# A change to a kernel

A Trainium2 kernel in Tile. Each change is traced through the code before it is run; then its result is given, and at the end why.

## The inputs

From the reference program:

~~~python
D_MODEL = 1024
BATCH = 1
SEQ = 128
DEPTH = 2
DEC_BATCH = 1
DEC_SEQ = 512
PAST_LEN = 128
GRID_W = 64
FNET_GROUPS = 4
FNET_GDIM = 64
FNET_WIDTH = FNET_GROUPS * FNET_GDIM
RET_HEADS = 6
RET_DK = 64
RET_DV = 64
HG_HEADS = 6
HG_DK = 64
HG_DV = 64
RET_WIDTH = RET_HEADS * RET_DV
HG_WIDTH = HG_HEADS * HG_DV
MIX_WIDTH = FNET_WIDTH + RET_WIDTH + HG_WIDTH
IN_SIZES = (FNET_WIDTH,
            RET_HEADS * RET_DK, RET_HEADS * RET_DK, RET_WIDTH, RET_WIDTH,
            HG_HEADS * HG_DK, HG_HEADS * HG_DK, HG_HEADS * HG_DK, HG_WIDTH, HG_WIDTH)
IN_WIDTH = sum(IN_SIZES)
D_FF = -(-(8 * D_MODEL) // (3 * 256)) * 256
CHUNK = 64
ROPE_BASE = 10000.0
LN_EPS = 1e-5
N_MOD = 6
ALPHA = (2 * DEPTH) ** 0.25
BETA = (8 * DEPTH) ** -0.25
kernel_name = "hybrid_fnet_retnet_hgrn2_diffusion_step"
_drawn_inputs = setup_inputs
def setup_inputs(seed: int = 0) -> dict:
    key = jax.random.key(seed)
    ks = jax.random.split(key, 17)
    f32 = jnp.float32
    def nrm(k, shape, s):
        return s * jax.random.normal(k, shape, f32)
    base_decay = np.log(-np.log(1.0 - 2.0 ** (-5.0 - np.arange(RET_HEADS))))
    return {
        "x_prompt": nrm(ks[0], (BATCH, SEQ, D_MODEL), 1.0),
        "x_sample": nrm(ks[1], (DEC_BATCH, DEC_SEQ, D_MODEL), 1.0),
        "c": nrm(ks[2], (DEC_BATCH, D_MODEL), 1.0),
        "state_ret": nrm(ks[3], (DEC_BATCH, DEPTH, 2, RET_HEADS, RET_DK, RET_DV), 0.5),
        "state_hgrn": nrm(ks[4], (DEC_BATCH, DEPTH, 2, HG_HEADS, HG_DK, HG_DV), 0.5),
        "c_ctx": nrm(ks[5], (D_MODEL,), 1.0),
        "w_mod": nrm(ks[6], (DEPTH, D_MODEL, N_MOD * D_MODEL), 0.5 * D_MODEL ** -0.5),
        "b_mod": nrm(ks[7], (DEPTH, N_MOD * D_MODEL), 0.02),
        "w_in": nrm(ks[8], (DEPTH, D_MODEL, IN_WIDTH), D_MODEL ** -0.5),
        "w_out": nrm(ks[9], (DEPTH, MIX_WIDTH, D_MODEL), BETA * MIX_WIDTH ** -0.5),
        "ret_log_decay": jnp.asarray(base_decay, f32) + nrm(ks[10], (DEPTH, 2, RET_HEADS), 0.05),
        "hg_lower_bound": nrm(ks[11], (2, DEPTH, HG_HEADS * HG_DK), 1.0),
        "ln_g": 1.0 + nrm(ks[12], (DEPTH, 2, D_MODEL), 0.02),
        "ln_b": nrm(ks[13], (DEPTH, 2, D_MODEL), 0.02),
        "w_gate": nrm(ks[14], (DEPTH, D_MODEL, D_FF), D_MODEL ** -0.5),
        "w_up": nrm(ks[15], (DEPTH, D_MODEL, D_FF), D_MODEL ** -0.5),
        "w_down": nrm(ks[16], (DEPTH, D_FF, D_MODEL), BETA * D_FF ** -0.5),
    }
def setup_inputs(seed=0):
    import zlib
    import numpy as np
    out = dict(_drawn_inputs(seed))
    spreads = {}
    factors = {'state_ret': 7.103, 'state_hgrn': 169.257}
    for name, (base, spread) in spreads.items():
        noise = np.random.default_rng([zlib.crc32(name.encode()), seed]).standard_normal(out[name].shape)
        drawn = base * np.exp(spread * noise) if base else spread * noise
        out[name] = __import__('jax').numpy.asarray(drawn.astype(out[name].dtype))
    for name, factor in factors.items():
        out[name] = (out[name] * factor).astype(out[name].dtype)
    return out
~~~

## The kernel

This version passes the check below. Parts that the changes do not touch are left out, as marked.

~~~python
from collections import deque
from contextlib import ExitStack
import concourse.bass as bass
import concourse.tile as tile
from concourse import mybir
from concourse._compat import with_exitstack
F32 = mybir.dt.float32
F32R = mybir.dt.float32r
BF16 = mybir.dt.bfloat16
U8 = mybir.dt.uint8
AF = mybir.ActivationFunctionType
ALU = mybir.AluOpType
L = 2
D = 1024
T = 640
NK = 8
NFF = 22
GROUPS = (((0, 4), (4, 4), (8, 4), (12, 4), (16, 6)), ((0, 4), (4, 4), (8, 4), (12, 4), (16, 6)))
ALPHA = float((2 * L) ** 0.25)
EPS = 1e-5
P = dict(pf=(0,), hf=0, hf4=2, vr0=1.0, vr=3.0, ew=5, lm=0, beg=12.0, dve=7.9, pace0=2.8, pace1=2.4, pace2=3.0, r=6.5, b=6.5, lev=2.4, v=6.1, hn=2.9, mixm=6.0, co=3.5, rco=4.0, rcs=3.0, norm=3.0)
HALVES = ((0, 256), (256, 384))
HH = (slice(0, 512), slice(512, 1024))
SWAP16 = [i ^ 16 for i in range(32)]
def pick(t2, p0, p1, off, dims):
    b = t2[p0:p1, 0:1]
    return bass.AP(b.tensor, b.offset + off, [list(list(b.ap)[0])] + [list(d) for d in dims])
class Slots:
    def __init__(self):
        self.rings, self.idle, self.held, self.size, self.n = {}, {}, {}, {}, 0
    def add(self, pool, kind, size, n, own=False):
        for i in range(n):
            self.rings[self.n] = (pool.ring(size, name=f"{kind}_{i}"), own)
            self.idle.setdefault(kind, deque()).append((self.n, self.n))
            self.n += 1
        self.size[kind] = size // 4
    def drop(self, *kinds):
        for kind in kinds:
            self.idle[kind] = deque(e for e in self.idle[kind] if not self.rings[e[1]][1])
    def lasting(self, kind):
        return [e for e in self.idle[kind] if not self.rings[e[1]][1]]
    def move(self, kind, to):
        e = self.lasting(kind)[0]
        self.idle[kind].remove(e)
        self.idle.setdefault(to, deque()).append(e)
        self.size[to] = self.size[kind]
    def view(self, kind, i, name, shape, dt):
        t = self.rings[i][0].tile([128, self.size[kind]], dt, name=name)
        n = 1
        for d in shape[1:]:
            n *= d
        v = t[:, 0:n]
        if len(shape) > 2:
            ax = "abcd"[:len(shape) - 1]
            v = v.rearrange(f"p ({' '.join(ax)}) -> p {' '.join(ax)}", **dict(zip(ax, shape[1:])))
        self.held[id(v)] = (kind, i, v)
        return v
    def get(self, kind, name, shape, dt=F32):
        assert self.idle[kind], f"no {kind} for {name}: {[n for n in self.names(kind)]}"
        return self.view(kind, self.idle[kind].popleft()[1], name, shape, dt)
    def names(self, kind):
        return [str(v.tensor.name) for k, i, v in self.held.values() if k == kind]
    def again(self, t, name, shape, dt=F32):
        kind, i, _ = self.held.pop(id(t))
        return self.view(kind, i, name, shape, dt)
    def rot(self, kind, name, shape, dt=F32):
        i = self.idle[kind].popleft()[1]
        self.idle[kind].append((self.n, i))
        v = self.view(kind, i, name, shape, dt)
        del self.held[id(v)]
        return v
    def free(self, *tiles):
        for t in tiles:
            kind, i, _ = self.held.pop(id(t))
            self.n += 1
            self.idle[kind].append((self.n, i))
    def oldest(self, kinds):
        return min((k for k in kinds if self.idle.get(k)), key=lambda k: self.idle[k][0])
    def can(self, **need):
        return all(sum(len(self.idle.get(c, ())) for c in (("wh", "vh") if k == "W" else (k,))) >= (n() if callable(n) else n)
                   for k, n in need.items())
class Order:
    def __init__(self):
        self.now = 0.0
        self.threads = []
    def pe(self, us):
        self.now += us
    def start(self, gen):
        self.threads.append([gen, 0.0, None])
# ... lines 90 to 103 left out
    def due(self, most=6):
        while most > 0 and self.step():
            most -= 1
    def finish(self):
        while self.threads:
            if not self.step():
                t = [th[1] for th in self.threads if th[1] > self.now]
                assert t, "threads wait for each other"
                self.now = min(t)
class Kernel:
    def __init__(self, ctx, tc, a, outs):
        self.tc, self.nc, self.a, self.outs = tc, tc.nc, a, outs
        nc = tc.nc
        PS = bass.MemoryType.PSUM
        self.const = ctx.enter_context(tc.tile_pool(name="const", bufs=1))
        self.wp = ctx.enter_context(tc.tile_pool(name="wp", bufs=1))
        self.actp = ctx.enter_context(tc.tile_pool(name="actp", bufs=1))
        self.psp = ctx.enter_context(tc.tile_pool(name="psp", bufs=8, space=PS))
        dram = ctx.enter_context(tc.tile_pool(name="dram", bufs=1, space=bass.MemoryType.DRAM))
# ... lines 123 to 129 left out
        self.xd = dram.tile([T, D], F32, name="xd")
        self.gd = dram.tile([L, 2, 2, D], F32, name="gd")
        c = self.const
        def load(name, shape, eng=nc.gpsimd):
            t = c.tile(list(shape), F32, name=name)
            eng.dma_start(t, a[name])
            return t
# ... lines 137 to 139 left out
        self.bonesr = c.tile([128, 128], F32R, name="bonesr")
# ... lines 141 to 145 left out
        self.mhalf = c.tile([128, 1], F32, name="mhalf")
        nc.vector.memset(self.mhalf, -0.5)
        self.epsc = c.tile([128, 1], F32, name="epsc")
        nc.vector.memset(self.epsc, EPS)
        self.jb = c.tile([128, 512], BF16, name="jb")
        self.modV = c.tile([128, L, 6, 2, NK], F32, name="modV")
        self.vT = c.tile([128, 32], F32, name="vT")
    def ps(self, name):
        return self.psp.tile([128, 512], F32, tag="ps", name=name, bufs=8)
    def ax(self, name, dt=F32R):
        return self.get("ax", name, (128, T), dt)
    def hts(self, name):
        return [self.actp.tile([128, NK, T], F32R, tag=f"hT{i}", name=f"{name}{i}", bufs=1) for i in range(2)]
    def split(self, raw, hi, lo, eng=None):
        self.nc.scalar.copy(hi, raw)
        (eng or self.nc.vector).tensor_tensor(lo, raw, hi.bitcast(F32), ALU.subtract)
    def loadw(self, src, kind=None, eng=None):
        kind = kind or self.mem.oldest(("wh", "vh"))[0]
        raw = self.mem.rot("wr", "wraw", (128, 1024))
        self.nc.sync.dma_start(raw, src)
        hi, lo = self.get(kind + "h", "whi", (128, 1024), F32R), self.get(kind + "l", "wlo", (128, 1024), F32R)
        self.split(raw, hi, lo, eng)
        return hi, lo
    def mm3(self, out, lh, ll, rh, rl, first, last):
        mm = self.nc.tensor.matmul
        mm(out, lh, rh, start=first, stop=False)
        mm(out, lh, rl, start=False, stop=False)
        mm(out, ll, rh, start=False, stop=last)
    def fm_half(self, w, hT, h, name):
        ps = self.ps(name)
        c0, n = HALVES[h]
        for k in range(NK):
            ks = slice(k * 128, (k + 1) * 128)
            self.mm3(ps[:, :n], w[0][:, ks], w[1][:, ks], hT[0][:, k, c0:c0 + n], hT[1][:, k, c0:c0 + n],
                     k == 0, k == NK - 1)
        return ps
    def silu_c(self, rp):
        nc = self.nc
        cvec = self.cvec
        cs = rp.tile([128, NK, 32], F32, name="cs")
        nc.vector.memset(cs, 0.0)
        csg = rp.tile([128, NK, 2], F32, name="csg")
        nc.scalar.activation(out=csg, in_=cvec, func=AF.Sigmoid)
        nc.vector.tensor_tensor(cs[:, :, 0:2], csg, cvec, ALU.mult)
        return cs
    def modulation0_k(self, ps, cs, wm, k):
        for j in range(4):
            c0 = 512 * (k % 2) + 128 * j
            self.nc.tensor.matmul(ps[32 * j:32 * j + 32, 0:128], cs[:, k, :], wm[:, c0:c0 + 128],
                                  start=(k == 0), stop=(k == NK - 1), tile_position=(0, 32 * j))
    def modulation0_rows(self, rp, ps):
        rows = rp.tile([128, 128], F32, tag="mrows", name="mrows", bufs=2)
        self.nc.vector.tensor_copy(rows, ps[:, 0:128])
        return rows
    def modulation0(self, rows, q):
        nc = self.nc
        pt = self.ps("modpt")
        nc.tensor.transpose(pt[:, 0:128], rows, self.ident)
        ks = slice(2 * q, 2 * q + 2)
        for w in range(2):
            src = pt[:, 0:128].rearrange("p (w b s) -> p w s b", w=2, b=2)[:, w, 0:2, :]
            nc.vector.tensor_tensor(self.modV[:, 0, w, :, ks], src,
                                    self.bmf[:, 0, w, ks].unsqueeze(1).to_broadcast([128, 2, 2]), ALU.add)
        v = self.modV[:, 0, 1, :, ks]
        nc.vector.tensor_scalar(v, v, 1.0, None, ALU.add)
    def modulation(self, l, which, pace, dve):
# ... lines 212 to 217 left out
        acc = self.const.tile([128, 6, 2, 2, NK], F32, name="acc", tag="acc", bufs=1)
        ahead, tails = deque(), deque()
        def load(h, n, k):
            wt = again(wts.popleft(), "wm", (128, 512))
            wts.append(wt)
            r0 = (which[n] * NK + k) * 128
            keep(nc.sync.dma_start(wt, self.a["w_modT"][l, r0:r0 + 128, h * 512:(h + 1) * 512]))
            ahead.append((h, n, k, wt))
        def finish_tails(left):
            while len(tails) > left:
                t, d = tails.popleft()
                keep(nc.scalar.activation(out=t, in_=t, func=AF.Copy, accum_out=d))
        for h in range(2):
            for s in range(2):
                csb[s] = again(csb[s], "csb", (128, 512))
                nc.sync.dma_start(csb[s], self.a["crow"][s, h * 512:(h + 1) * 512].unsqueeze(0).to_broadcast([128, 512]))
                if dve:
                    j = again(wts.popleft(), "junk", (128, 512))
# ... lines 236 to 258 left out
        for n, w in enumerate(which):
            v = self.modV[:, l, w] if w not in (2, 5) else acc[:, n, 0]
            nc.vector.tensor_tensor(v, acc[:, n, 0], acc[:, n, 1], ALU.add)
            nc.vector.tensor_tensor(v, v, self.bmf[:, l, w].unsqueeze(1).to_broadcast([128, 2, NK]), ALU.add)
            if w in (1, 4):
                nc.vector.tensor_scalar(v, v, 1.0, None, ALU.add)
# ... lines 265 to 271 left out
    def ln_rs(self, sp, st):
        nc = self.nc
        ag = sp.tile([128, 2], F32, tag="bnag", name="bnag", bufs=2)
        nc.vector.bn_aggr(ag, st)
        ve = sp.tile([128, 1], F32, tag="bnve", name="bnve", bufs=2)
        nc.gpsimd.tensor_scalar(ve, ag[:, 1:2], EPS, None, ALU.add)
        rs = sp.tile([128, 1], F32, tag="bnrs", name="bnrs", bufs=2)
        nc.gpsimd.tensor_tensor(rs, ve, self.mhalf, ALU.pow)
        return ag, rs
    def ln_scale(self, sp, st):
        ag, rs = self.ln_rs(sp, st)
        nm = sp.tile([128, 1], F32, tag="bnnm", name="bnnm", bufs=2)
        self.nc.vector.tensor_scalar(nm, ag[:, 0:1], rs, -1.0, ALU.mult, ALU.mult)
        return rs, nm
    def stats(self, sp):
        return sp.tile([128, 2, 6], F32, tag="bnst", name="bnst", bufs=4)
    def norm(self, sp, x, st):
        nc = self.nc
        rs, nm = self.ln_scale(sp, st)
        xn = sp.tile([128, D], F32, tag="y", name="xn", bufs=2)
        for h in range(2):
            nc.scalar.activation(out=xn[:, HH[h]], in_=x[:, HH[h]], func=AF.Identity, scale=rs, bias=nm)
        return xn
    def norm_T(self, sp, l, which, t, xn, hT, fast, parts=((0, 4), (4, 4))):
        nc = self.nc
        s = 1 if t == 4 else 0
        for k0, n in parts:
            pt = self.ps("lnT")
            for kk in range(n):
                k = k0 + kk
                nc.tensor.transpose(pt[:, kk * 128:(kk + 1) * 128], xn[:, k * 128:(k + 1) * 128], self.ident)
            hf = sp.tile([128, n, 128], F32, tag="hf", name="hf", bufs=2)
            for kk in range(n):
# ... lines 305 to 311 left out
            hs = hT[0][:, k0:k0 + n, t * 128:(t + 1) * 128]
            nc.scalar.copy(hs, hf)
            (nc.vector if fast else nc.gpsimd).tensor_tensor(hT[1][:, k0:k0 + n, t * 128:(t + 1) * 128], hf,
                                                             hs.bitcast(F32), ALU.subtract)
    def unit(self, fn, needs=(), us=2.6, mem=None):
        self.units.append((fn, tuple(needs), us, mem or {}))
    def have(self, *keys):
        return all(self.at.get(k, 1e18) <= self.o.now for k in keys)
    def mark(self, key, us=0.0):
        self.at[key] = self.o.now + us
    def run_units(self, ahead=6):
        o = self.o
        while self.units:
            o.due()
            for i, (fn, needs, us, mem) in enumerate(self.units[:ahead]):
                if self.have(*needs) and self.can(**mem):
                    del self.units[i]
                    fn()
                    o.pe(us)
                    break
            else:
# ... lines 333 to 335 left out
    def tm_weights(self, l, g):
        return [self.loadw(self.a["w_tm"][l, g, j]) for j in range(2)]
    def tm_part(self, ps, t, ws, hT, half):
        for k in range(4 * half, 4 * half + 4):
            wh, wl = ws[half]
            ks = slice((k % 4) * 256, (k % 4 + 1) * 256)
            ts = slice(t * 128, (t + 1) * 128)
            self.mm3(ps[:, 0:256], hT[0][:, k, ts], hT[1][:, k, ts], wh[:, ks], wl[:, ks], k == 0, k == NK - 1)
    def tm_unit(self, l, g, t, ws, hT):
        ps = self.ps("tps")
        for half in range(2):
            self.tm_part(ps, t, ws, hT, half)
        if g == 3:
            self.mark(("V", l, g, t), P["v"])
            self.nc.scalar.copy(self.Us[:, t, :] if t < 4 else self.Up, ps[:, 0:256])
        else:
            self.tm_out(l, g, t, ps, 2)
    def tm_out(self, l, g, t, ps, n):
        self.mark(("V", l, g, t), P["v"])
        for j in range(n):
            i = 2 * g + j
            dst = (self.VH[i] if i < 3 else self.VR[i - 3])[:, t, :]
            (self.nc.scalar.copy if j % 2 else self.nc.vector.tensor_copy)(dst, ps[:, j * 128:(j + 1) * 128])
    def tm_part0(self, ps, t, w, hT, q):
        ts = slice(t * 128, (t + 1) * 128)
        for k in (2 * q, 2 * q + 1):
            ks = slice((k % 2) * 512, (k % 2 + 1) * 512)
            self.mm3(ps, hT[0][:, k, ts], hT[1][:, k, ts], w[0][:, ks], w[1][:, ks], k == 0, k == NK - 1)
    def v_tiles(self, names):
        return [self.get("ax", n, (128, 5, 128)) for n in names]
    def tm_units(self, l, g, hT, needs=()):
        ws = {}
        def one(t):
            if g not in ws:
                ws[g] = self.tm_weights(l, g)
            self.tm_unit(l, g, t, ws[g], hT)
            if t == 4:
                for w in ws[g]:
                    self.free(*w)
        for t in range(5):
            self.unit(lambda t=t: one(t), [("hT", l, t)] + list(needs), 2.6, {"W": 2} if t == 0 else None)
    def mixers(self, l, hT, mp):
        nc, a, o = self.nc, self.a, self.o
        self.mp = mp
        wa = a["w_fm"][l]
        mem = self.mem
        mem.add(mp, "m4", 4096, 4, True)
        mem.add(mp, "m3", 3072, 6, True)
        mem.add(mp, "m2", 2048, 8, True)
        self.raws, self.mix = [None] * 6, [None] * NK
        mskf = self.m4("mskf", (128, 7, 128))
        nc.sync.dma_start(mskf, a["masks"])
        self.msk = mp.tile([128, 7, 128], U8, name="msk")
        nc.vector.tensor_copy(self.msk, mskf)
        self.free(mskf)
        self.forget_bounds(l)
        self.PF, self.PK = self.m3("PF", (128, 2, 3, 128)), self.m3("PK", (128, 2, 3, 128))
        self.Pq = self.m2("Pq", (128, 3, 128))
        self.Us, self.Up = self.m4("Us", (128, 4, 256)), self.m2("Up", (128, 256))
        self.hg = {}
        if l == 0:
            o.start(self.modulation(0, (2, 3, 4), P["pace0"], True))
        w = {}
        def half(i, h, name, us):
            if h == 0:
                w[i] = self.loadw(wa[i])
            ps = self.fm_half(w[i], hT, h, name)
            if h:
                self.free(*w[i])
            return ps
        hn = [[("hT", l, 0), ("hT", l, 1)], [("hT", l, 2), ("hT", l, 3), ("hT", l, 4)]]
        def b_unit(c, i, h):
            ps = half(3 * c + i, h, f"p{i}", 0)
            if i == 0 and h == 0:
                self.hg[c] = (self.m4("F", (128, 2, 512)), self.m4("K", (128, 2, 512)), self.m2("q"))
            F, K, q = self.hg[c]
            cols = slice(h * 256, (h + 1) * 256)
            if i < 2:
                parts = [(ps[:, 0:256], F[:, 1 - i, cols], K[:, i, cols])]
                if h:
                    parts.append((ps[:, 256:384], self.PF[:, 1 - i, c, :], self.PK[:, i, c, :]))
# ... lines 417 to 425 left out
            else:
                for src, d in [(ps[:, 0:256], q[:, cols])] + ([(ps[:, 256:384], self.Pq[:, c, :])] if h else []):
                    nc.scalar.activation(out=d, in_=src, func=AF.Sigmoid)
                    nc.vector.tensor_tensor(d, d, src, ALU.mult)
# ... lines 430 to 469 left out
        def add(fn, n, *args, needs=(), mem=({}, {})):
            def run(h):
                fn(*args, h)
                self.mark(("u", l, fn, *args, h))
            first = []
            if n > 1 and args != (0, 0):
                c, i = args
                first = [("u", l, fn, c, i - 1, 1) if i else ("u", l, fn, c - 1, n - 1, 1)]
            for h in range(2):
                self.unit(lambda h=h: run(h), hn[h] + list(needs) + (first if h == 0 else [("u", l, fn, *args, 0)]),
                          2.6 if h == 0 else 3.9, dict(mem[h], W=1) if h == 0 else mem[h])
# ... lines 481 to 493 left out
        def early_weights():
            for n, k in enumerate(self.korder):
                i = max(0, n - 2)
                yield lambda: ("u", l, e_unit, min(P["ew"] + i, 5), 0) in self.at and self.can(W=2 if n < 7 else 1)
                self.wo[k] = self.loadw(a["w_out"][l, k * 128:(k + 1) * 128, :])
        def more_room():
            yield lambda: self.have(("Hdone",), ("Rdone",), ("Fdone",))
            for _ in range(4):
                yield lambda: len(mem.lasting("m4")) >= 2
                mem.move("m4", "vh")
                mem.move("m4", "vl")
# ... lines 505 to 519 left out
    def m4(self, name, shape=(128, 1024), dt=F32):
        return self.get("m4", name, shape, dt)
    def m3(self, name, shape=(128, 768), dt=F32):
        return self.get("m3", name, shape, dt)
    def m2(self, name, shape=(128, 512), dt=F32):
        return self.get("m2", name, shape, dt)
    def forget_bounds(self, l):
        nc, mp, hlb = self.nc, self.mp, self.hlb
        if l == 0:
            return
        mxv = mp.tile([128, 2, 3], F32, name="mxv")
        nc.vector.tensor_tensor(mxv, hlb[:, :, 0, :], hlb[:, :, 1, :], ALU.max)
        ex = mp.tile([128, 2, 2, 3], F32, name="ex")
        for d in range(2):
            nc.vector.tensor_tensor(ex[:, :, d, :], hlb[:, :, d, :], mxv, ALU.subtract)
        nc.scalar.activation(out=ex, in_=ex, func=AF.Exp)
        sm = mp.tile([128, 2, 3], F32, name="sm")
        nc.vector.tensor_tensor(sm, ex[:, :, 0, :], ex[:, :, 1, :], ALU.add)
        nc.vector.reciprocal(sm, sm)
        for d in range(2):
            nc.vector.tensor_tensor(ex[:, :, d, :], ex[:, :, d, :], sm, ALU.mult)
        self.lb = mp.tile([128, 2, 3], F32, name="lbv")
        nc.vector.tensor_tensor(self.lb, ex[:, :, 0, :], ex[:, :, 1, :], ALU.add)
        nc.vector.tensor_tensor(self.lb, self.lb, ex[:, :, 0, :], ALU.subtract)
        self.om = mp.tile([128, 2, 3], F32, name="om")
        nc.vector.tensor_scalar(self.om, self.lb, -1.0, 1.0, ALU.mult, ALU.add)
    def decays(self, l):
        nc, mp, a = self.nc, self.mp, self.a
        rt = self.m2("rt", (128, 4, 128))
        nc.sync.dma_start(rt, a["rtab"])
        ct_ = mp.tile([128, 2], F32, name="ctab")
# ... lines 551 to 553 left out
        ea = mp.tile([128, 2, 6], F32, name="ea")
        nc.scalar.activation(out=ea, in_=self.lda[:, l], func=AF.Exp)
        nc.vector.tensor_scalar(ea, ea, -1.0, None, ALU.mult)
        ec = mp.tile([128, 3, 2], F32, name="ec")
        nc.scalar.activation(out=ec, in_=self.ldc[:, l], func=AF.Exp)
        nc.vector.tensor_scalar(ec, ec, -1.0, None, ALU.mult)
        self.gam = mp.tile([128, 3, 2], F32, name="gam")
        nc.scalar.activation(out=self.gam, in_=ec, func=AF.Exp, scale=128.0)
        self.zt = mp.tile([128, 2, 6], F32, name="zt")
# ... lines 563 to 569 left out
        DT = self.DT = self.m3("DT", (128, 6, 128))
# ... lines 571 to 573 left out
        nc.scalar.activation(out=DT, in_=DT, func=AF.Exp)
        nc.vector.tensor_tensor(DT, DT, self.ident.unsqueeze(1).to_broadcast([128, 6, 128]), ALU.add)
        self.free(rt)
    def cross_states(self, l, kind, ct, KT, Tsc, V, S):
        nc, a = self.nc, self.a
        pu = self.ps("U")[:, 0:384].rearrange("p (d n v) -> p d n v", d=2, n=3)
        for n in range(3):
            for d in range(2):
                tt, cc = (4, n) if ct is None else ((n if d == 0 else n + 1), ct)
                for hh in range(2):
                    hs = slice(64 * hh, 64 * hh + 64)
                    nc.tensor.matmul(pu[hs, d, n, :], KT[:, d, n, hs], V[cc][:, tt, hs], start=True, stop=True)
        self.o.pe(1.35)
        self.free(KT)
        if ct is None:
            fs = self.m2("fs", (128, 2, 3, 64))
            nc.scalar.copy(fs, pu)
            for hh in range(2):
                for d in range(2):
# ... lines 593 to 601 left out
    def new_states(self, l, kind, ct):
        S = self.m4("S", (128, 2, 4, 64))
        for hh in range(2):
            hs = slice(64 * hh, 64 * hh + 64)
            self.nc.sync.dma_start(S[hs, :, 0, :], self.a["s0"][l, kind, ct, hs, :, hs])
        if kind == 0:
            self.center(S[:, :, 0, :], S[:, :, 0, :], 2, 1)
        return S
    def cross_out(self, kind, ct, AT, S, Qd, V):
        nc = self.nc
        base = 3 if kind == 0 else 0
        po = self.ps("o")
        nu = 3 if ct is None else 4
        for u in range(nu):
            tt, cc = (4, u) if ct is None else (u, ct)
            out = po[:, u * 128:(u + 1) * 128]
            if ct is not None:
                for d in range(2):
                    for hh in range(2):
                        hs = slice(64 * hh, 64 * hh + 64)
                        nc.tensor.matmul(out[hs], S[hs, d, u if d == 0 else 3 - u, :], Qd[d][hs, u * 128:(u + 1) * 128],
                                         start=(d == 0), stop=False)
            for hh in range(2):
                v = V[cc][:, tt] if ct is not None or kind else self.prompt_v(cc)[:, 0]
                nc.tensor.matmul(out[64 * hh:64 * hh + 64], v[:, 64 * hh:64 * hh + 64], AT[:, hh, u, :],
                                 start=(ct is None), stop=True)
        self.o.pe(3.2 if ct is not None else 1.0)
        self.free(AT)
        if ct is None:
            for c in range(3):
                nc.scalar.copy(self.raws[base + c][:, 512:640], po[:, c * 128:(c + 1) * 128])
            self.free(*V)
        else:
            self.free(S)
            self.owed -= kind == 0
            self.raws[base + ct] = self.get("ax", "raw", (128, T))
            nc.scalar.copy(self.raws[base + ct][:, 0:512], po)
    def center(self, out, x, n, heads=2):
        nc = self.nc
        m = self.mp.tile([128, 8], F32, tag="cmean", name="cmean", bufs=1)[:, 0:n]
        xv, ov = (v.rearrange("p a (h v) -> p a h v", h=heads) for v in (x, out))
        m4 = m.rearrange("p (a h) -> p a h", h=heads)
        nc.vector.tensor_reduce(m4, xv, axis=mybir.AxisListType.X, op=ALU.add)
        nc.vector.scalar_tensor_tensor(ov, m4.unsqueeze(3).to_broadcast([128, n // heads, heads, 64]), -1.0 / 64, xv,
                                       ALU.mult, ALU.add)
    def hgrn(self, l, ct):
# ... lines 648 to 652 left out
        if ct is None:
            bases = (self.PF, self.PK, self.Pq)
            F, K = (t.rearrange("p d c w -> p d (c w)") for t in (self.PF, self.PK))
            q = self.Pq.rearrange("p c w -> p (c w)")
        else:
            bases = self.hg.pop(ct)
            F, K, q = bases
        nu = 3 if ct is None else 4
        W = nu * 128
        Qx = self.m4("Qx", (128, 2, W))
        ks = self.m2("ks", (128, W))
        nc.gpsimd.tensor_tensor(ks, K[:, 0, :], K[:, 1, :], ALU.add)
        nc.vector.tensor_tensor(Qx, F, q.unsqueeze(1).to_broadcast([128, 2, W]), ALU.mult)
        AT = self.m4("AT", (128, 2, nu, 128))
        Qf, Kf = Qx.rearrange("p d w -> p (d w)"), K.rearrange("p d w -> p (d w)")
        Tt, toff = F.rearrange("p d w -> p (d w)"), 0
        Tn, tnext = self.m4("Tm", (128, 2 * W)), 0
        Cs = deque(self.m2("C") for _ in range(2))
        def composite(lev):
            s = 1 << lev
            C = self.mem.again(Cs.popleft(), "C", (128, W))
            Cs.append(C)
            nc.scalar.copy(pick(C, 0, 128, 0, [[2 * s, W // s // 2], [s, 2], [1, s]]),
                           pick(Kf, 0, 128, 0, [[2 * s, W // s // 2], [W + s, 2], [1, s]]))
            return C
        C = composite(0)
        yield 2.0
        pd = [self.ps("pd") for _ in range(2)]
        for u in range(nu):
            for hh in range(2):
                pr, us = slice(64 * hh, 64 * hh + 64), slice(u * 128, (u + 1) * 128)
                nc.tensor.matmul(pd[hh][:, us], ks[pr, us], q[pr, us], start=True, stop=True)
        self.o.pe(0.44 * nu)
        self.free(ks, bases[2])
        for hh in range(2):
            nc.scalar.copy(AT[:, hh], pd[hh][:, 0:W].rearrange("p (u i) -> p u i", u=nu))
        yield 1.0
        S = None
        for lev in range(7):
            s = 1 << lev
            nb = W // s
            np_ = nb // 2
            pl = [self.ps("pl") for _ in range(2)]
            for u in range(nu):
                for hh in range(2):
                    p0 = 64 * hh
                    nc.tensor.matmul(pl[hh][:, u * 128:(u + 1) * 128], C[p0:p0 + 64, u * 128:(u + 1) * 128],
                                     pick(Qf, p0, p0 + 64, u * 128, [[2 * s, 64 // s], [W + s, 2], [1, s]]),
                                     start=True, stop=True)
            self.o.pe(0.44 * nu)
            for d in range(2):
                kv = pick(Kf, 0, 128, d * (W + s), [[2 * s, np_], [1, s]])
                tv = pick(Tt, 0, 128, toff + (nb + 1 if d == 0 else 0), [[2, np_], [0, s]])
                self.kv.tensor_tensor(kv, kv, tv, ALU.mult)
            if lev < 6:
                C = composite(lev + 1)
            self.kv.tensor_tensor(pick(Tn, 0, 128, tnext, [[np_, 2], [1, np_]]),
                                  pick(Tt, 0, 128, toff, [[nb, 2], [2, np_]]),
                                  pick(Tt, 0, 128, toff + 1, [[nb, 2], [2, np_]]), ALU.mult)
            qv = pick(Qf, 0, 128, 0, [[W + s, 2], [2 * s, np_], [1, s]])
            nc.vector.tensor_tensor(qv, qv, pick(Tt, 0, 128, toff + 1, [[nb - 1, 2], [2, np_], [0, s]]), ALU.mult)
            for hh in range(2):
                pv = pl[hh][:, 0:W].rearrange("p (u i) -> p u i", u=nu)
                if lev < 5:
                    nc.vector.copy_predicated(AT[:, hh], self.msk[:, lev, :].unsqueeze(1).to_broadcast([128, nu, 128]), pv)
                else:
                    for b in range(128 // s):
                        rows, cols = (slice(s * i, s * i + s) for i in (b, b ^ 1))
                        nc.scalar.copy(AT[rows, hh, :, cols], pv[rows, :, cols])
            Tt, toff, tnext = Tn, tnext, tnext + 2 * np_
            if lev == 0:
                self.free(bases[0])
            if lev == 5:
                self.free(*Cs)
            if lev == 4 and ct is not None:
                yield lambda: self.can(m4=1)
                S = self.new_states(l, 1, ct)
            if lev == 1:
                self.mark(("Hfree", ct))
            yield P["lev"]
        self.mark(("Hlast", ct))
        yield lambda: self.can(m3=1)
        pk = [self.ps("pk") for _ in range(2)]
        KT = self.m3("KT", (128, 2, 3, 128))
        for d in range(2):
            for n in range(3):
                u = n if ct is None or d == 0 else n + 1
                nc.tensor.transpose(pk[d][:, n * 128:(n + 1) * 128], K[:, d, u * 128:(u + 1) * 128], self.ident)
            nc.scalar.copy(KT[:, d], pk[d][:, 0:384].rearrange("p (n c) -> p n c", n=3))
        self.o.pe(0.7)
        self.free(bases[1])
        yield 1.6
        Tsc = lambda d, c: Tn[:, toff + (1 - d) * nu + c:toff + (1 - d) * nu + c + 1]
        yield lambda: self.have(*(("V", l, g, t) for g in (0, 1) for t in range(5)))
        self.cross_states(l, 1, ct, KT, Tsc, self.VH, S)
        self.free(Tn)
        yield P["co"]
        yield lambda: ct is None or self.can(ax=1)
        self.cross_out(1, ct, AT, S, (Qx[:, 1, :], Qx[:, 0, :]), self.VH)
        self.free(Qx)
        if ct is None:
            self.mark(("Hdone",), 0.0)
    def prompt_v(self, c):
        t, i = self.RP[c // 2], 3 + c % 2
        return t[:, i:i + 1, :]
    def retention(self, l, ct):
# ... lines 759 to 766 left out
        else:
            q, k = bases = (self.rqk.pop((ct, 0)), self.rqk.pop((ct, 1)))
        nu = 3 if ct is None else 4
        pl = [self.ps("pr") for _ in range(2)]
        for u in range(nu):
            for hh in range(2):
                pr, us = slice(64 * hh, 64 * hh + 64), slice(u * 128, (u + 1) * 128)
                nc.tensor.matmul(pl[hh][:, us], k[pr, us], q[pr, us], start=True, stop=True)
        pk = self.ps("pk")
        for u in range(nu):
            nc.tensor.transpose(pk[:, u * 128:(u + 1) * 128], k[:, u * 128:(u + 1) * 128], self.ident)
        self.o.pe(0.55 * nu)
        KT = self.m3("KT", (128, 2, 3, 128))
        pkv = pk.rearrange("p (u h k) -> p u h k", u=4, h=2)
        for d in range(2):
            kt = KT[:, d].rearrange("p u (h k) -> p u h k", h=2)
            if ct is None:
                z = self.zt[:, d, :].rearrange("p (c h) -> p c h", h=2).unsqueeze(3).to_broadcast([128, 3, 2, 64])
                nc.vector.tensor_tensor(kt, pkv[:, 0:3], z, ALU.mult)
            else:
# ... lines 787 to 790 left out
        AT = self.m4("AT", (128, 2, nu, 128))
        for hh in range(2):
            if ct is None:
                dv = self.DT.rearrange("p (c h) i -> p h c i", h=2)[:, hh]
            else:
                dv = self.DT[:, 2 * ct + hh, :].unsqueeze(1).to_broadcast([128, nu, 128])
            nc.vector.tensor_tensor(AT[:, hh], pl[hh][:, 0:nu * 128].rearrange("p (u i) -> p u i", u=nu), dv, ALU.mult)
        Qd = S = None
        if ct is not None:
            Qx = self.m4("Qr", (128, 2, 512))
            for d in range(2):
                nc.gpsimd.tensor_tensor(Qx[:, d, :].rearrange("p (u i) -> p u i", u=4),
                                        q.rearrange("p (u i) -> p u i", u=4),
                                        self.G[:, ct, d, :].unsqueeze(1).to_broadcast([128, 4, 128]), ALU.mult)
            Qd = (Qx[:, 0, :], Qx[:, 1, :])
            S = self.new_states(l, 0, ct)
            V = self.VR[ct]
# ... lines 808 to 814 left out
        yield lambda: ct is None or self.can(ax=1)
        self.cross_out(0, ct, AT, S, Qd, self.VR)
        self.mark(("Rlast", l, ct))
        if ct is None:
# ... lines 819 to 823 left out
    def head_norms(self, l, kind):
# ... lines 825 to 828 left out
        HV = ((0, 320), (320, 320))
# ... lines 830 to 839 left out
        for i in range(3):
            sq = sqs[i]
            for c0, n in HV:
                pv = self.ps("var")
                ins = [(self.bonesr, p[:, c0:c0 + n]) for p in parts[i]] if kind else [(self.bones, sq[:, c0:c0 + n])]
                for w, x in ins:
                    nc.tensor.matmul(pv[:, :n], w, x, start=x is ins[0][1], stop=x is ins[-1][1])
                nc.scalar.activation(out=sq[:, c0:c0 + n], in_=pv[:, :n], func=AF.Ln, bias=self.epsc)
            if kind:
                self.free(*parts[i])
# ... lines 850 to 857 left out
    def fourier(self, l):
        nc, a, mp = self.nc, self.a, self.mp
        yield lambda: self.have(*(("V", l, 3, t) for t in range(5))) and self.can(m4=3, m3=3, ax=2)
        U = self.Us
# ... lines 862 to 872 left out
        of = [self.ax(f"of{c}", F32) for c in range(2)]
        for par in range(2):
# ... lines 875 to 882 left out
            for c in range(2):
                ch = slice(c * 128, (c + 1) * 128)
                pf = self.ps("fp")
                for tt in range(2):
# ... lines 887 to 895 left out
                for cs in range(2):
                    cc = slice(cs * 256, (cs + 1) * 256)
                    self.mm3(po[:, 0:256], c64r[:, 0, cs, :], c64r[:, 1, cs, :], ph[:, cc], plo[:, cc], cs == 0, cs == 1)
                self.o.pe(0.7)
                nc.scalar.copy(of[c][:, 0:512].rearrange("p (k r) -> p r k", r=2)[:, par, :], po[:, 0:256])
                yield 0.5
            self.free(ph, plo)
        self.free(ue, c64r)
        for c in range(2):
            ch = slice(c * 128, (c + 1) * 128)
            pp = self.ps("fpp")
            nc.tensor.matmul(pp[:, 0:256], self.Up[:, ch], dp, start=True, stop=True)
            p2 = self.m2("p2", (128, 256))
            nc.scalar.copy(p2, pp[:, 0:256])
            yield 1.0
            po = self.ps("fo")
            for cs in range(2):
                nc.tensor.matmul(po[:, 0:128], c64[:, cs, :], p2[:, cs * 128:(cs + 1) * 128], start=(cs == 0), stop=(cs == 1))
            self.o.pe(0.9)
            nc.scalar.copy(of[c][:, 512:640], po[:, 0:128])
# ... lines 916 to 924 left out
    def feed(self, l, fp):
        nc, a, o = self.nc, self.a, self.o
        korder, wo = self.korder, self.wo
        xr = fp.tile([128, 5, D], F32, name="xr")
        for t in range(5):
            nc.sync.dma_start(xr[:, t, :], (a["x"] if l == 0 else self.xd)[t * 128:(t + 1) * 128, :])
        def pin(ins, late):
            if late:
                self.tc.keep_in_program_order(ins)
        def gates(g):
            r = []
            for s in range(2):
                gt = fp.tile([128, D], F32, tag="gate", name="gate", bufs=2)
                pin(nc.sync.dma_start(gt, self.gd[l, g, s, :].unsqueeze(0).to_broadcast([128, D])), g)
                r.append(gt)
            return r
        def lnpar(i):
            r = []
            for nm in ("ln_g", "ln_b"):
                v = fp.tile([128, D], F32, tag=nm, name=nm)
                pin(nc.sync.dma_start(v, a[nm][l, i, :].unsqueeze(0).to_broadcast([128, D])), i)
                r.append(v)
            return r
        def residual(t, h, ps, g, first, st=None):
            x, gt = xr[:, t, HH[h]], g[1 if t == 4 else 0]
            nc.vector.tensor_tensor(ps, ps, gt[:, HH[h]], ALU.mult)
            if first:
                nc.vector.scalar_tensor_tensor(x, x, ALPHA, ps, ALU.mult, ALU.add)
            else:
                nc.vector.tensor_tensor(x, x, ps, ALU.add)
            if st is not None:
                nc.vector.bn_stats(st[:, h, :], x)
        def post(t, x, st, par, key, which, hT, dst):
# ... lines 958 to 960 left out
            y = fp.tile([128, D], F32, tag="y", name="y", bufs=2)
            mu = fp.tile([128, 1], F32, tag="bnmu", name="bnmu", bufs=2)
# ... lines 963 to 979 left out
            def later():
                yield begin + P["beg"] - o.now
                for part in ((0, 4), (4, 4)):
                    with self.tc.high_priority(offset=2000):
                        self.norm_T(fp, key[1], which, t, xn, hT, fast, (part,))
                    o.pe(0.45)
                    if not fast and part[0] == 0:
                        yield 0.1
                self.mark(key, P["norm"])
# ... lines 989 to 1018 left out
        def later_modulation():
            yield lambda: ("gu", l, P["lm"]) in self.at
            if l == 0:
                yield from self.modulation(0, (5,), P["pace1"], False)
                yield from self.modulation(1, range(6), P["pace2"], False)
# ... lines 1024 to 1028 left out
        def gu_unit(f, h):
            if f not in wgu:
                wgu[f] = (self.loadw(a["w_gate"][l, f]), self.loadw(a["w_up"][l, f], eng=nc.gpsimd if f in P["pf"] else None))
                sgs[f] = fp.tile([128, T], F32, tag="sg", name="sg", bufs=1)
# ... lines 1033 to 1068 left out
        def last(t, x, st):
            if l < L - 1:
                post(t, x, st, par1, ("hT", l + 1, t), 0, hT, self.xd[t * 128:(t + 1) * 128, :])
            else:
                post(t, x, st, par1, None, 0, None,
                     self.outs["ys"][t * 128:(t + 1) * 128, :] if t < 4 else self.outs["yp"])
        def gu(f, h):
            self.unit(lambda: gu_unit(f, h), hn[h] + ([("gu", l, f)] if h else []), 5.2 if h == 0 else 7.8,
                      {"W": 2} if h == 0 else {"ax": 2})
# ... lines 1078 to 1095 left out
            def tm2(g, t):
                if g not in ws:
                    ws[g] = self.tm_weights(l + 1, g)
                    self.mark(("tm2", g))
                self.tm_unit(l + 1, g, t, ws[g], hT)
                left[g] -= 1
                if not left[g]:
                    for w in ws[g]:
                        self.free(*w)
# ... lines 1105 to 1115 left out
def trunk(ctx: ExitStack, tc: tile.TileContext, a, outs):
    ctx.enter_context(tc.manual_schedule(engines={mybir.EngineType.PE}))
    K = Kernel(ctx, tc, a, outs)
    nc = tc.nc
    K.o, K.units, K.at, K.dve, K.kv = Order(), [], {}, 0.0, nc.gpsimd
    hT = K.hts("hT")
    with tc.tile_pool(name="ini", bufs=1) as ip:
# ... lines 1123 to 1128 left out
        def load_x(*ts):
            for t in ts:
                xt = ip.tile([128, D], F32, tag="x0", name="x0", bufs=5)
                nc.sync.dma_start(xt, a["x"][t * 128:(t + 1) * 128, :])
                xts.append(xt)
        load_x(*range(5))
        for q in range(4):
            for kp in range(4):
# ... lines 1137 to 1139 left out
                else:
                    w = ip.tile([128, 1024], F32, tag="wm", name="wm", bufs=4)
# ... lines 1142 to 1151 left out
        pss, mps = [None] * 5, [None] * 4
        def weights(q, *ks):
            if mps[q] is None:
                mps[q] = K.ps("modps")
            for k in ks:
                K.modulation0_k(mps[q], cs, wms[4 * q + k // 2], k)
        def norm(t, q):
            K.norm_T(ip, 0, 0, t, xts[t], hT, t % 2 == 0, ((2 * q, 2),))
        def part(t, q):
            if q == 0:
                pss[t] = K.ps("tps")
            K.tm_part0(pss[t], t, ws[q], hT, q)
            if q == 3:
                K.tm_out(0, 0, t, pss[t], 4)
                K.mark(("V", 0, 1, t), P["v"])
# ... lines 1167 to 1189 left out
    for l in range(L):
        K.VR += K.v_tiles(("VR1", "VR2"))
        with tc.tile_pool(name=f"M{l}", bufs=1) as mp:
            K.mixers(l, hT, mp)
        with tc.tile_pool(name=f"F{l}", bufs=1) as fp:
            hT = K.feed(l, fp)
def _tables():
    import numpy as np
    f = np.float32
    def r12(v):
        v = np.ascontiguousarray(v, f)
        b = v.view(np.uint32)
        b = (b + np.uint32(0x7FF) + ((b >> np.uint32(12)) & np.uint32(1))) & np.uint32(0xFFFFF000)
        return b.view(f)
# ... lines 1204 to 1208 left out
    t["rtab"] = np.stack([np.maximum(rel, 0), np.maximum(-rel, 0), np.tile(i + 1, (128, 1)), np.tile(128 - i, (128, 1))],
# ... lines 1210 to 1212 left out
    for lev in range(7):
# ... lines 1214 to 1223 left out
    def two_parts(v):
        v = v.astype(f)
        h = r12(v)
        return np.stack([h, v - h])
# ... lines 1228 to 1245 left out
    def n(v):
        return np.asarray(v)
# ... lines 1248 to 1257 left out
    tiles = []
# ... lines 1259 to 1279 left out
        for hh in range(2):
# ... lines 1281 to 1283 left out
_OUTS = {"yp": (128, D), "ys": (512, D), "sr": (L, 2, 6, 64, 64), "sh": (L, 2, 6, 64, 64)}
def kernel(**inputs):
# ... lines 1286 to 1290 left out
    for k, v in _arrange(**inputs).items():
        arrays[f"in_{k}"] = v
        args[k] = nc.dram_tensor(f"in_{k}", v.shape, mybir.dt.from_np(v.dtype), kind="ExternalInput").ap()
    for k, s in _OUTS.items():
        outs[k] = nc.dram_tensor(f"out_{k}", s, F32, kind="ExternalOutput").ap()
# ... lines 1296 to 1301 left out
~~~

## The check

Each version is built for the chip and then run in the instruction-level simulator with its race detector on. The run must end, and the outputs must be finite and agree with the reference within bounds. A version can fail by a data race, a semaphore race, a deadlock, NaN or inf, wrong values, a read of memory that it has not written, or a refusal by the build. The simulator fills memory that was never written with NaN and refuses most reads of bytes that still belong to an earlier tile. Tile gives a tile its slot at its first write; tiles of one tag take their slots in the order in which the code first writes them, while other ready work may be reordered; a deadlock over slots is found when the kernel is built.

## Change 1, to the kernel above

~~~diff
--- before.py
+++ after.py
@@ -385,8 +385,9 @@
         self.raws, self.mix = [None] * 6, [None] * NK
         mskf = self.m4("mskf", (128, 7, 128))
         nc.sync.dma_start(mskf, a["masks"])
-        self.msk = mp.tile([128, 7, 128], U8, name="msk")
-        nc.vector.tensor_copy(self.msk, mskf)
+        self.msk = mp.tile([128, 5, 64], U8, name="msk")
+        for b in (slice(0, 64), slice(64, 128)):
+            nc.vector.tensor_copy(self.msk[b], mskf[b, 0:5, b])
         self.free(mskf)
         self.forget_bounds(l)
         self.PF, self.PK = self.m3("PF", (128, 2, 3, 128)), self.m3("PK", (128, 2, 3, 128))
@@ -677,28 +678,34 @@
             return C
         C = composite(0)
         yield 2.0
-        pd = [self.ps("pd") for _ in range(2)]
-        for u in range(nu):
-            for hh in range(2):
-                pr, us = slice(64 * hh, 64 * hh + 64), slice(u * 128, (u + 1) * 128)
-                nc.tensor.matmul(pd[hh][:, us], ks[pr, us], q[pr, us], start=True, stop=True)
+        A = AT.rearrange("p h u i -> p (h u) i")
+        def halves(ps):
+            return ps[:, 0:W].rearrange("p (g i) -> p g i", i=64)
+        def blocks():
+            for u in range(nu):
+                for hh in range(2):
+                    for b in range(2):
+                        t0 = u * 128 + 64 * b
+                        yield slice(64 * hh, 64 * hh + 64), slice(64 * b, 64 * b + 64), hh * nu + u, b, t0
+        pd = self.ps("pd")
+        for pr, rows, g, b, t0 in blocks():
+            nc.tensor.matmul(halves(pd)[rows, g], ks[pr, t0:t0 + 64], q[pr, t0:t0 + 64], start=True, stop=True)
         self.o.pe(0.44 * nu)
         self.free(ks, bases[2])
-        for hh in range(2):
-            nc.scalar.copy(AT[:, hh], pd[hh][:, 0:W].rearrange("p (u i) -> p u i", u=nu))
+        nc.scalar.copy(A[:, :, 0:64], halves(pd))
         yield 1.0
         S = None
         for lev in range(7):
             s = 1 << lev
             nb = W // s
             np_ = nb // 2
-            pl = [self.ps("pl") for _ in range(2)]
-            for u in range(nu):
-                for hh in range(2):
-                    p0 = 64 * hh
-                    nc.tensor.matmul(pl[hh][:, u * 128:(u + 1) * 128], C[p0:p0 + 64, u * 128:(u + 1) * 128],
-                                     pick(Qf, p0, p0 + 64, u * 128, [[2 * s, 64 // s], [W + s, 2], [1, s]]),
-                                     start=True, stop=True)
+            pl = self.ps("pl")
+            for pr, rows, g, b, t0 in blocks():
+                if lev < 6:
+                    qs = pick(Qf, pr.start, pr.stop, t0, [[2 * s, 32 // s], [W + s, 2], [1, s]])
+                else:
+                    qs = Qf[pr, (1 - b) * W + t0 + 64 - 128 * b:(1 - b) * W + t0 + 128 - 128 * b]
+                nc.tensor.matmul(halves(pl)[rows, g], C[pr, t0:t0 + 64], qs, start=True, stop=True)
             self.o.pe(0.44 * nu)
             for d in range(2):
                 kv = pick(Kf, 0, 128, d * (W + s), [[2 * s, np_], [1, s]])
@@ -711,14 +718,18 @@
                                   pick(Tt, 0, 128, toff + 1, [[nb, 2], [2, np_]]), ALU.mult)
             qv = pick(Qf, 0, 128, 0, [[W + s, 2], [2 * s, np_], [1, s]])
             nc.vector.tensor_tensor(qv, qv, pick(Tt, 0, 128, toff + 1, [[nb - 1, 2], [2, np_], [0, s]]), ALU.mult)
-            for hh in range(2):
-                pv = pl[hh][:, 0:W].rearrange("p (u i) -> p u i", u=nu)
-                if lev < 5:
-                    nc.vector.copy_predicated(AT[:, hh], self.msk[:, lev, :].unsqueeze(1).to_broadcast([128, nu, 128]), pv)
-                else:
-                    for b in range(128 // s):
-                        rows, cols = (slice(s * i, s * i + s) for i in (b, b ^ 1))
-                        nc.scalar.copy(AT[rows, hh, :, cols], pv[rows, :, cols])
+            pv = halves(pl)
+            if lev < 5:
+                nc.vector.copy_predicated(A[:, :, 0:64], self.msk[:, lev, :].unsqueeze(1).to_broadcast([128, 2 * nu, 64]), pv)
+            elif lev == 5:
+                for b in range(4):
+                    rows, cols = slice(32 * b, 32 * b + 32), slice(32 - 32 * (b % 2), 64 - 32 * (b % 2))
+                    nc.scalar.copy(A[rows, :, cols], pv[rows, :, cols])
+            else:
+                nc.scalar.copy(A[64:128, :, 64:128], A[64:128, :, 0:64])
+                for b in range(2):
+                    rows, cols = slice(64 * b, 64 * b + 64), slice(64 - 64 * b, 128 - 64 * b)
+                    nc.scalar.copy(A[rows, :, cols], pv[rows])
             Tt, toff, tnext = Tn, tnext, tnext + 2 * np_
             if lev == 0:
                 self.free(bases[0])
~~~

### Trace

1. Hunks in order.
 - `mixers`: `msk` shrinks from `(128, 7, 128)` to `(128, 5, 64)` U8; two `tensor_copy` calls fill it from `mskf[b, 0:5, b]`.
 - `hgrn`, before the levels: view `A` of `AT`, helpers `halves` and `blocks`. `pd` goes from two PSUM tiles to one, and one copy goes to `A[:, :, 0:64]`.
 - `hgrn`, matmuls per level: `pl` goes from two PSUM tiles to one, with 64x64 products and a separate query slice at `lev == 6`.
 - `hgrn`, evacuation: predicated copy for levels 0-4, four copies at level 5, one move and two copies at level 6.

2. Mask. For `b = slice(0, 64)`, `mskf[0:64, 0:5, 0:64]` goes to `msk[0:64]`, shape (64, 5, 64) on both sides. For `slice(64, 128)`, partitions and columns 64:128 are taken. Only levels 0-4 are read later. The largest has s = 16, so its pairs lie in blocks of 32, inside a 64-block. The mask values come from `_tables`, whose lines are partly left out; the level 5 and 6 copies that pair `(b, b ^ 1)` show the pattern. Both rectangles are written before any `copy_predicated`. This closes.

3. Views. `AT` is (128, 2, nu, 128). With h stride nu*128 and u stride 128, `(h u)` merges to 2*nu groups. With nu = 4, `halves` gives ps[:, 0:512] as 8 groups of 64, exactly one 2 KiB bank. With nu = 3 it gives 384 columns as 6 groups. `g = hh * nu + u` runs 0..7 or 0..5, which matches `(h u)`. Shapes agree.

4. Are the diagonal products right? For u = 0, hh = 0, b = 1: t0 = 64, `ks[0:64, 64:128]` gives 64 output rows, placed at rows 64:128, group 0. The columns are queries 64:128, stored locally as 0:64. So the lower half's diagonal block sits in columns 0:64 until level 6. One copy fills all rows of `A[:, :, 0:64]`, so later predicated copies change only written bytes.

5. Do the level queries match? At lev 0, `[[2, 32], [W+1, 2], [1, 1]]` gives 64 elements from t0. At lev 5, `[[64, 1], [W+32, 2], [1, 32]]` also gives 64. Even sub-blocks read direction 0 and odd ones direction 1, as before. At lev 6, b = 0 gives W + 128u + 64 through W + 128u + 128, which is direction 1, second half. b = 1 gives 128u through 128u + 64, which is direction 0, first half. Both equal the old pattern's two halves. The values hold.

6. Evacuation. At lev 5, b = 0 takes rows 0:32, columns 32:64; b = 1 takes 32:64, 0:32; b = 2 takes 64:96, local 32:64; b = 3 takes 96:128, 0:32. That is the XOR pair in local columns. At lev 6, `A[64:128, :, 64:128]` receives the lower diagonal first. Then rows 0:64 receive columns 64:128, and rows 64:128 receive columns 0:64. All three run on ScalarE, and the overwrite of columns 0:64 follows the read of them in program order on the same tile, which Tile tracks. Every quarter of `AT` is written before `cross_out` reads it. `pv[rows]` is 64 x 2nu x 64, equal to the destination. VectorE and ScalarE write F32 to SBUF with one PSUM input. No legality problem.

7. Slots and lifetimes. `ps` uses fewer of the 8 PSUM slots. `ks` and `bases[2]` are freed after the `pd` products as before. `AT` still gets its first write before level 0. No new wait for a slot appears.

8. Accumulation bits. Every product has `start=True, stop=True`, and nothing accumulates across products. Clearing the bits of a quadrant loses no data, so this part is harmless.

9. Which part of the array writes which bank? A product's contraction rows start at partition 64*hh, so its row tile starts at 0 or 64; its output starts at partition 64*b, so its column tile is 0 or 64. The removed code wrote `pd[hh]` and `pl[hh]`: row tile 0 had its own bank and row tile 64 another. The new order for u = 0 is: hh 0 b 0 = tile (0, 0), group 0; hh 0 b 1 = (0, 64), group 0; hh 1 b 0 = (64, 0), group 4; hh 1 b 1 = (64, 64), group 4. All four go to the one bank of `pd`.

10. Can (0, 0) and (64, 0) be in flight together? They use disjoint array rows, and both write partitions 0:64, quadrants 0 and 1, of the same bank, at columns 0:64 and 256:320. The Trainium skill on PSUM states that different row tiles may not access the same bank at the same time, that nothing in the ISA restricts it, and that two such writes into one bank x quadrant raise a collision or give silently wrong sums. Disjoint columns do not help. The TensorE page says products in distinct row groups run concurrently, starting about 4 ns apart, although they start and complete in order. So queue order does not separate their writes.

11. Does something else order them? Tile gives two TensorE instructions in one bank queue order only, which is enough except across row tiles. `manual_schedule` for PE keeps the written order and adds no wait shown. Between hh 0 and hh 1 inside `blocks()` stands only the b = 1 product of hh 0, on another column tile. No evacuation falls between. `self.o.pe(0.44 * nu)` only advances a Python number. The middle trip u = 2 repeats the pattern: (0, 0) into group 2, then (64, 0) into group 6. The last trip u = 3 writes groups 3 and 7. The same holds for `pl` at all seven levels.

12. Does other code already do this? In `cross_out` the K = 64 products use `out[hs]` with `S[hs, ...]`, so row tile 0 meets only partitions 0:64 and row tile 64 only 64:128; these are different quadrants. In `retention`, `pl[hh]` keeps one bank per row tile. `cross_states` contracts over all 128 partitions. The printed code thus avoids what step 9 introduces.

13. Weighing. Indices, values, slots and operands close. The one open fault is the pair of row tiles sharing a bank and quadrants in `pd`, first met in the first `hgrn` thread and repeated for `pl`. It is expected to be reported as a PSUM conflict between unordered TensorE writes, provided the simulator models concurrent row tiles. If it treats TensorE as serial, the values would come out right.

Verdict before the run: it fails with a data race (chance of passing: 27 in 100).

### Result

The version failed with a data race.

~~~text
PsumBankConflict: PSUM bank conflict (core 0): PE WRITE(pd_1079) and the earlier PE WRITE(pd_1079) both use PSUM bank 4, partitions 0-31, and nothing orders them: the earlier instruction is PE instruction #485 and engine PE is only synchronized with PE instructions through #412. PSUM collision: two Tensor Engine matmuls from different row tiles (stationary operands at SBUF partitions 0 and 64, tiling mode 64x64) write the same PSUM bank quadrant (partitions 0-63 and 0-63) without ordering. The PE array runs different row tiles of one tiling mode concurrently; on trn2 this is NRT error 1004 (PSUM_COLLISION) at 4 or more fp32 columns per matmul and silently wrong sums at 1-2 columns.
Prior Instruction I-1080 :  PE Matmult wait:S[DVE_49]>=105 out=[dt.float32@pd_1079_set:[[512, 64], [1, 64]]] in=[dt.float32@q_816_set:[[512, 64], [1, 64]], dt.float32@ks_1040_set:[[512, 64], [1, 64]]] start_tensor_calc=True stop_tensor_calc=True tile_size=(64, 64) tile_position=(0, 0) 
Current Instruction I-1082 :  PE Matmult out=[dt.float32@pd_1079_set+256:[[512, 64], [1, 64]]] in=[dt.float32@q_816_set+32768:[[512, 64], [1, 64]], dt.float32@ks_1040_set+32768:[[512, 64], [1, 64]]] start_tensor_calc=True stop_tensor_calc=True tile_size=(64, 64) tile_position=(64, 0) 
~~~

## Trying a fix

Steps 9 to 11 found this. I-1080 is the `u = 0`, `hh = 0`, `b = 0` product at (0, 0), and I-1082 is its `hh = 1` twin at (64, 0), offset 256, group 4, in `pd_1079`. Each `hh` needs its own bank, in `pl` too.

~~~diff
--- before.py
+++ after.py
@@ -681,5 +681,5 @@
         A = AT.rearrange("p h u i -> p (h u) i")
         def halves(ps):
-            return ps[:, 0:W].rearrange("p (g i) -> p g i", i=64)
+            return ps[:, 0:W // 2].rearrange("p (u i) -> p u i", i=64)
         def blocks():
             for u in range(nu):
@@ -687,11 +687,12 @@
                     for b in range(2):
                         t0 = u * 128 + 64 * b
-                        yield slice(64 * hh, 64 * hh + 64), slice(64 * b, 64 * b + 64), hh * nu + u, b, t0
-        pd = self.ps("pd")
-        for pr, rows, g, b, t0 in blocks():
-            nc.tensor.matmul(halves(pd)[rows, g], ks[pr, t0:t0 + 64], q[pr, t0:t0 + 64], start=True, stop=True)
+                        yield slice(64 * hh, 64 * hh + 64), slice(64 * b, 64 * b + 64), hh, u, b, t0
+        pd = [self.ps("pd") for _ in range(2)]
+        for pr, rows, hh, u, b, t0 in blocks():
+            nc.tensor.matmul(halves(pd[hh])[rows, u], ks[pr, t0:t0 + 64], q[pr, t0:t0 + 64], start=True, stop=True)
         self.o.pe(0.44 * nu)
         self.free(ks, bases[2])
-        nc.scalar.copy(A[:, :, 0:64], halves(pd))
+        for hh in range(2):
+            nc.scalar.copy(AT[:, hh, :, 0:64], halves(pd[hh]))
         yield 1.0
         S = None
@@ -700,11 +701,11 @@
             nb = W // s
             np_ = nb // 2
-            pl = self.ps("pl")
-            for pr, rows, g, b, t0 in blocks():
+            pl = [self.ps("pl") for _ in range(2)]
+            for pr, rows, hh, u, b, t0 in blocks():
                 if lev < 6:
                     qs = pick(Qf, pr.start, pr.stop, t0, [[2 * s, 32 // s], [W + s, 2], [1, s]])
                 else:
                     qs = Qf[pr, (1 - b) * W + t0 + 64 - 128 * b:(1 - b) * W + t0 + 128 - 128 * b]
-                nc.tensor.matmul(halves(pl)[rows, g], C[pr, t0:t0 + 64], qs, start=True, stop=True)
+                nc.tensor.matmul(halves(pl[hh])[rows, u], C[pr, t0:t0 + 64], qs, start=True, stop=True)
             self.o.pe(0.44 * nu)
             for d in range(2):
@@ -719,16 +720,18 @@
             qv = pick(Qf, 0, 128, 0, [[W + s, 2], [2 * s, np_], [1, s]])
             nc.vector.tensor_tensor(qv, qv, pick(Tt, 0, 128, toff + 1, [[nb - 1, 2], [2, np_], [0, s]]), ALU.mult)
-            pv = halves(pl)
-            if lev < 5:
-                nc.vector.copy_predicated(A[:, :, 0:64], self.msk[:, lev, :].unsqueeze(1).to_broadcast([128, 2 * nu, 64]), pv)
-            elif lev == 5:
-                for b in range(4):
-                    rows, cols = slice(32 * b, 32 * b + 32), slice(32 - 32 * (b % 2), 64 - 32 * (b % 2))
-                    nc.scalar.copy(A[rows, :, cols], pv[rows, :, cols])
-            else:
+            if lev == 6:
                 nc.scalar.copy(A[64:128, :, 64:128], A[64:128, :, 0:64])
-                for b in range(2):
-                    rows, cols = slice(64 * b, 64 * b + 64), slice(64 - 64 * b, 128 - 64 * b)
-                    nc.scalar.copy(A[rows, :, cols], pv[rows])
+            for hh in range(2):
+                pv = halves(pl[hh])
+                if lev < 5:
+                    nc.vector.copy_predicated(AT[:, hh, :, 0:64], self.msk[:, lev, :].unsqueeze(1).to_broadcast([128, nu, 64]), pv)
+                elif lev == 5:
+                    for b in range(4):
+                        rows, cols = slice(32 * b, 32 * b + 32), slice(32 - 32 * (b % 2), 64 - 32 * (b % 2))
+                        nc.scalar.copy(AT[rows, hh, :, cols], pv[rows, :, cols])
+                else:
+                    for b in range(2):
+                        rows, cols = slice(64 * b, 64 * b + 64), slice(64 - 64 * b, 128 - 64 * b)
+                        nc.scalar.copy(AT[rows, hh, :, cols], pv[rows])
             Tt, toff, tnext = Tn, tnext, tnext + 2 * np_
             if lev == 0:
~~~

Each bank now receives products of one row tile only, and its two column tiles fill different quadrants. The count returns to two PSUM tiles per set, as in the passing version. Each holds `W // 2` columns, 256 or 192, all written before they are read. The level 6 move still precedes both overwrites. What remains is a refusal of a sliced view or a wrong value that the race hid; the index arithmetic speaks against both. Chance of passing: 88 in 100.

The patched version passed the check.

The pass confirms that separate tiles for `hh` 0 and 1 remove the reported conflict in `pd` and leave none in `pl`; the patched version was not run on a chip. The patch cures the fault by placement, with no wait added. It gives up the single PSUM tile per product set and the evacuation of both `hh` by the same copies (only the level 6 move still covers both), but keeps the 64-column products and the small mask. No run tested the `pl` hunk alone.

## Why change 1 failed

The rule that decides the case is in the Trainium skill's PSUM page: different row tiles may not write one bank and quadrant at the same time, the ISA does not prevent it, and software must order them. Before the change, `pd[hh]` and `pl[hh]` gave each row tile its own PSUM tile, so queue order was enough. A chip would be harmed: the page reports error 1004 at four or more fp32 columns, and these products have 64.

The trace in hindsight. Steps 9 to 11 decided it, and they hold: they name the two row tiles in one bank with no evacuation or wait between. Step 6 is false where it says "write F32 to SBUF with one PSUM input": the level 6 move `nc.scalar.copy(A[64:128, :, 64:128], A[64:128, :, 0:64])` has no PSUM input. Step 13's doubt whether the simulator models concurrent row tiles is settled: it does. The patched version keeps the 64-column products, the level 6 query slice and the small mask, and copies the same rectangles once per `hh` with the level 6 move first, so the values argued in steps 2, 5 and 6 hold in the simulator. Step 2 rested on the left-out `_tables`. The `pl` conflict at all seven levels was never reported on its own, since the failing run stopped at `pd`.

To carry over. When a change puts matmuls of small K that start at different SBUF partitions (different row tiles) into one PSUM tile, list row tile, tiling mode, output partitions and bank for each product: two row tiles of one tiling mode in one bank and quadrant need an ordering, separate banks or separate quadrants, even at disjoint columns.
